# A change to a kernel

A Trainium2 kernel in raw Bass. Each change is traced through the code before it is run; then its result is given, and at the end why.

## The inputs

From the reference program:

~~~python
D_MODEL = 2048
BATCH = 1
SEQ = 256
DEPTH = 2
CHUNK = 64
HEAD_DIM = 64
N_Q_HEADS = 16
N_KV_HEADS = 2
GQA_GROUP = N_Q_HEADS // N_KV_HEADS
ATTN_WIDTH = N_Q_HEADS * HEAD_DIM
KV_WIDTH = N_KV_HEADS * HEAD_DIM
WINDOW = 128
WINDOW_CHUNKS = WINDOW // CHUNK
CONV_CH = D_MODEL - ATTN_WIDTH
CONV_WIDTH = 31
SHORT_CONV_WIDTH = 3
SHORT_CONV_CH = D_MODEL
EVEN_IN = 2 * CONV_CH + ATTN_WIDTH + 2 * KV_WIDTH
ODD_IN = 3 * SHORT_CONV_CH
D_FF = -(-8 * D_MODEL // (3 * 256)) * 256
N_EVEN = (DEPTH + 1) // 2
N_ODD = DEPTH // 2
RMS_EPS = 1e-6
LN_EPS = 1e-5
MASK_VALUE = -1e30
kernel_name = 'hybrid_conformer_swa_shortconv_encoder'
_drawn_inputs = setup_inputs
def setup_inputs(seed: int = 0) -> dict:
    key = jax.random.key(seed)
    ks = jax.random.split(key, 20)
    f32 = jnp.float32
    res_scale = (2.0 * DEPTH) ** -0.5
    def nrm(k, shape, s):
        return jax.random.normal(k, shape, f32) * s
    return {
        'x': jax.random.normal(ks[0], (BATCH, SEQ, D_MODEL), f32),
        'mix_norm_g': 1.0 + nrm(ks[1], (DEPTH, D_MODEL), 0.02),
        'ffn_norm_g': 1.0 + nrm(ks[2], (DEPTH, D_MODEL), 0.02),
        'hy_w_in': nrm(ks[3], (N_EVEN, D_MODEL, EVEN_IN), D_MODEL ** -0.5),
        'hy_w_out': nrm(ks[4], (N_EVEN, D_MODEL, D_MODEL), D_MODEL ** -0.5 * res_scale),
        'conv_dw_w': nrm(ks[5], (N_EVEN, CONV_WIDTH, CONV_CH), CONV_WIDTH ** -0.5),
        'conv_dw_b': nrm(ks[6], (N_EVEN, CONV_CH), 0.02),
        'conv_ln_g': 1.0 + nrm(ks[7], (N_EVEN, CONV_CH), 0.02),
        'conv_ln_b': nrm(ks[8], (N_EVEN, CONV_CH), 0.02),
        'q_norm_g': 1.0 + nrm(ks[9], (N_EVEN, HEAD_DIM), 0.02),
        'k_norm_g': 1.0 + nrm(ks[10], (N_EVEN, HEAD_DIM), 0.02),
        'attn_sinks': nrm(ks[11], (N_EVEN, N_Q_HEADS), 1.0),
        'sc_w_in': nrm(ks[12], (N_ODD, D_MODEL, ODD_IN), D_MODEL ** -0.5),
        'sc_conv_w': nrm(ks[13], (N_ODD, SHORT_CONV_WIDTH, SHORT_CONV_CH), SHORT_CONV_WIDTH ** -0.5),
        'sc_w_out': nrm(ks[14], (N_ODD, SHORT_CONV_CH, D_MODEL), SHORT_CONV_CH ** -0.5 * res_scale),
        'ffn_w_gate': nrm(ks[15], (DEPTH, D_MODEL, D_FF), D_MODEL ** -0.5),
        'ffn_w_up': nrm(ks[16], (DEPTH, D_MODEL, D_FF), D_MODEL ** -0.5),
        'ffn_w_down': nrm(ks[17], (DEPTH, D_FF, D_MODEL), D_FF ** -0.5 * res_scale),
    }
def setup_inputs(seed=0):
    import zlib
    import numpy as np
    out = dict(_drawn_inputs(seed))
    spreads = {}
    factors = {'mix_norm_g': 3.378,
     'ffn_norm_g': 4.727,
     'conv_dw_b': 4.867,
     'conv_ln_g': 8.0,
     'conv_ln_b': 8.0,
     'q_norm_g': 8.0,
     'k_norm_g': 8.0,
     'attn_sinks': 3.106}
    for name, (base, spread) in spreads.items():
        noise = np.random.default_rng([zlib.crc32(name.encode()), seed]).standard_normal(out[name].shape)
        drawn = base * np.exp(spread * noise) if base else spread * noise
        out[name] = __import__('jax').numpy.asarray(drawn.astype(out[name].dtype))
    for name, factor in factors.items():
        out[name] = (out[name] * factor).astype(out[name].dtype)
    return out
~~~

## The kernel

This version passes the check below. Parts that the changes do not touch are left out, as marked.

~~~python
from contextlib import ExitStack
import concourse.bass as bass
from concourse import mybir
F32 = mybir.dt.float32
F32R = mybir.dt.float32r
ALU = mybir.AluOpType
ACT = mybir.ActivationFunctionType
AX_X = mybir.AxisListType.X
P = 128
NB = 512
RING = 4
SLOT_K = 2
RMS_EPS = 1e-6
LN_EPS = 1e-5
def ds(start, size):
    return bass.ds(start, size)
# ... lines 17 to 23 left out
        self.highs = {}
        self.lows = {}
# ... lines 26 to 36 left out
        self.highs[name] = len(self.highs)
        if low:
            self.lows[name] = len(self.lows)
def encoder_kernel(nc, x_in, w_in, w_out, sc_in, sc_out, w_gate, w_up, w_down, cols_in, tables_in, out):
    SEQ, D = x_in.shape
    FF = w_gate.shape[2]
    DEPTH = w_gate.shape[0]
    TT = SEQ // P
    KD = D // P
    KF = FF // P
    NJ = D // NB
    NF = FF // NB
    BK = NB // P
    CHUNK, HD, HQ, HKV = 64, 64, 16, 2
    GQ = HQ // HKV
    AW = HQ * HD
    CC = D - AW
    KC = CC // P
    TAPS = 31
    PAD = TAPS - 1
    KVW = HKV * HD
    assert TT == 2 and DEPTH == 2 and KVW == P and CC == 2 * NB and AW == 2 * NB
    SD = KD // SLOT_K
    SF = KF // SLOT_K
    SH = SD // 2
# ... lines 62 to 75 left out
    plan.job("g0", 1, KD)
    plan.job("a0", 0, KD)
    plan.job("kv", 1, KD)
# ... lines 79 to 84 left out
    for nb in range(NJ):
        plan.job(("attn_out", 0, nb), nb % 2, KC // 2)
    for nb in range(NJ):
        plan.job(("attn_out", 1, nb), nb % 2, KC // 2)
# ... lines 89 to 105 left out
    for q in range(KC // 2):
        plan.split(("ln", q))
    for nb in range(NJ):
# ... lines 109 to 118 left out
        for nb in range(NJ):
# ... lines 120 to 133 left out
    for nb in range(NJ):
# ... lines 135 to 139 left out
    JOB, GROUP, HIGH, LOW, SLOTS = plan.jobs, plan.groups, plan.highs, plan.lows, plan.slots
    assert SLOTS % RING == 0
    assert all(JOB[("gate", la, 0)][0] % RING == 0 for la in range(DEPTH)) and JOB[("cg", 0)][0] % RING == 0
    with ExitStack() as ctx:
        def sb(name, shape, dt=F32, stack=ctx):
            return stack.enter_context(nc.sbuf_tensor(name, shape, dt))
# ... lines 146 to 150 left out
        w_raw = sb("w_raw", [P, RING, SLOT_K, NB])
        w_hi = sb("w_hi", [P, RING, SLOT_K, NB], F32R)
        w_lo = sb("w_lo", [P, RING, SLOT_K, NB], F32R)
# ... lines 154 to 157 left out
        mixed = sb("mixed", [P, TT, NB])
        gated = sb("gated", [P, TT, NB])
        scaled = sb("scaled", [P, TT, BK, P])
        junk = sb("junk", [P, NB])
        sumsq = sb("sumsq", [P, TT, NJ])
        meansq = sb("meansq", [P, TT])
# ... lines 164 to 169 stand in the diff
            uT = sb("uT", [P, KC, PAD + SEQ], F32, early)
            cv = sb("cv", [P, KC, SEQ], F32, early)
            products = sb("products", [P, 4, SEQ], F32, early)
            qT = sb("qT", [P, GQ, SEQ], F32, early)
            kT = sb("kT", [P, HKV, SEQ], F32, early)
            kv_tok = sb("kv_tok", [P, TT, 2 * KVW], F32, early)
# ... lines 176 to 179 left out
            ln_r = sb("ln_r", [P, SEQ], F32, early)
            ln_t = sb("ln_t", [P, SEQ], F32, early)
# ... lines 182 to 195 left out
        with ExitStack() as late:
            zT_hi = sb("zT_hi", [P, KD, SEQ], F32R, late)
            zT_lo = sb("zT_lo", [P, KD, SEQ], F32R, late)
            bg_tok = sb("bg_tok", [P, TT, NB], F32, late)
            cT = sb("cT", [P, BK, 2 + SEQ], F32, late)
# ... lines 201 to 216 stand in the diff
        conv_acc = pairs[2][0]
        heads_acc = pairs[2][1]
        x_loaded = [sem(f"x_loaded{b}") for b in range(NJ)]
# ... lines 220 to 232 left out
        meansq_ready = sem("meansq_ready")
        root_ready = sem("root_ready")
        rstd_ready = sem("rstd_ready")
# ... lines 236 to 245 left out
        tap_done = sem("tap_done")
        product_ready = sem("product_ready")
        pool_tap_done = sem("pool_tap_done")
# ... lines 249 to 256 left out
        act_step = sem("act_step")
# ... lines 258 to 262 left out
        def blk(b):
            return slice(b * NB, (b + 1) * NB)
# ... lines 265 to 268 left out
        def _(sp):
# ... lines 270 to 272 left out
            def load_slot(s, source, cols_n=NB):
                r = s % RING
                sp.dma_start(w_raw[:, r, :, 0:cols_n], source).then_inc(w_loaded[r], 16)
            def load_job(s0, w, k0, slots, start, per=0, rep=0, cols_n=NB, swap=False):
                view = w.rearrange("(k p) n -> p k n", p=P)[:, :, ds(start, cols_n)]
                for q in ([1, 0] if swap else [0, 1]) + list(range(2, slots)):
                    k = k0 + SLOT_K * q
                    if swap and q == 1:
                        place_free(s0, per, rep)
# ... lines 282 to 294 stand in the diff
            for nb in range(NJ):
                load_job(JOB[("conv_out", nb)][0], w_out, 0, SH, nb * NB)
            def ffn(layer):
                s0 = JOB[("gate", layer, 0)][0]
                with sp.Fori(1, NF + 1) as n:
                    i = n - 1
                    load_job(s0, w_gate[layer], 0, SD, i * NB, 2 * SD, i)
                    load_job(s0 + SD, w_up[layer], 0, SD, i * NB, 2 * SD, i)
                for nb in range(NJ):
                    load_job(JOB[("down", layer, nb)][0], w_down[layer], 0, SF, nb * NB)
            ffn(0)
            s0 = JOB[("cg", 0)][0]
            with sp.Fori(1, NJ + 1) as n:
                j = n - 1
                load_job(s0, sc_in, 0, SD, j * NB + D, 3 * SD, j)
                load_job(s0 + SD, sc_in, 0, SD, j * NB + 2 * D, 3 * SD, j)
                load_job(s0 + 2 * SD, sc_in, 0, SD, j * NB, 3 * SD, j, swap=True)
            for nb in range(NJ):
                load_job(JOB[("sc_out", nb)][0], sc_out, 0, SD, nb * NB)
            ffn(1)
            for nb in range(NJ):
                _, pair, uses = JOB[("down", 1, nb)]
# ... lines 317 to 321 left out
        def _(pool):
            nc.gpsimd.memset(ones[:, :], 1.0 / CC).then_inc(ones_ready, 1)
# ... lines 324 to 327 left out
            def add_taps(a, b):
                for n in range(a, min(b, len(pool_taps))):
                    c, k = pool_taps[n]
                    if k == 0:
# ... lines 332 to 338 stand in the diff
            for s in range(1, first_ffn, 2):
                low(s, s % RING)
# ... lines 341 to 345 left out
        def _(pe):
            def slots(job, q0, q1, hi, lo, k0=0, per=0, rep=0, pair_per=0, n=NB, last=None):
                s0, pair, uses = JOB[job]
# ... lines 349 to 351 left out
                for q in range(q0, q1):
# ... lines 353 to 355 left out
                    for kk in range(SLOT_K):
                        k = k0 + SLOT_K * q + kk
                        first, end = (q == 0 and kk == 0), (q == last - 1 and kk == SLOT_K - 1)
                        for t in range(TT):
                            o = pairs[pair][t][:, 0:n]
                            nc.tensor.matmul(o, hi[:, k, tok(t)], w_hi[:, r, kk, 0:n], start=first, stop=False)
# ... lines 362 to 374 left out
            def x_transposes(norm, b):
                for t in range(TT):
                    transposes(("x", norm, b, t),
                               [xs[:, t, b * NB + k * P:b * NB + (k + 1) * P] for k in range(BK)])
            def x_split(norm, b):
                pe.wait_ge(lo_ready, LOW[("x", norm, b, TT - 1)] + 1)
            def read_out(job, per=0, rep=0):
                _, pair, uses = JOB[job]
                pe.wait_ge(pair_read[pair], uses + 1 + per * rep)
            def block_transposes(name, source, per=0, rep=0):
# ... lines 385 to 393 stand in the diff
                pe.wait_ge(qk_normed, 2 + g)
                for t in range(TT):
# ... lines 396 to 413 left out
            def value_products(hh, r):
# ... lines 415 to 419 left out
                for m in range(per):
                    j = per * r + m
                    for c in range(kb):
                        at = (m * kb + c) * P
                        mm = nc.tensor.matmul(heads_acc[:, j * HD:(j + 1) * HD],
                                              gated[:, (P_BEFORE[hh] + r) % 2, at:at + P],
                                              kv_tok[:, c, KVW + g * HD:KVW + (g + 1) * HD],
# ... lines 427 to 439 left out
                    pe.wait_ge(o_ready, 2 * g + t + 1)
                    transposes(("o", g, t), [mixed[:, t, k * P:(k + 1) * P] for k in range(4)])
# ... lines 442 to 447 stand in the diff
            block_transposes(("u", 0), mixed)
            slots("kv", 4, SD, xT_hi, xT_lo, n=2 * KVW)
# ... lines 450 to 471 left out
            def attn_out(g, nb, q0, q1):
                slots(("attn_out", g, nb), q0, q1, mT_hi, mT_lo, k0=KC + KC // 2 * g, last=2)
# ... lines 474 to 488 left out
            heads_transposes(1)
            heads_split(1)
# ... lines 491 to 500 stand in the diff
            for c in range(KC):
                if c % 2 == 0:
                    pe.wait_ge(ln_sq_ready, c // 2 + 1)
                mm = nc.tensor.matmul(tbank[b][:, 0:SEQ], ones[:, :], ln_sq[:, c, :], start=(c == 0), stop=(c == KC - 1))
# ... lines 505 to 586 left out
        def _(act):
            steps = [0]
            def link(ins):
                steps[0] += 1
                ins.then_inc(act_step, 1)
                act.wait_ge(act_step, steps[0])
            def highs(s_from, s_to, per=0, rep=0):
                for s in range(s_from, min(s_to, SLOTS)):
                    r = s % RING
                    act.wait_ge(w_loaded[r], 16 * (s // RING + 1) + (16 * per // RING) * rep)
                    if s >= RING:
                        act.wait_ge(w_used, s - RING + 1 + per * rep)
                    nc.scalar.activation(w_hi[:, r, :, :], w_raw[:, r, :, :], ACT.Copy).then_inc(w_hi_ready, 1)
            def job_done(job, per=0, rep=0, slots=SD):
                s0, pair, _ = JOB[job]
                act.wait_ge(w_used, s0 + slots + per * rep)
                return pair
            def high_of_scaled(name, dest, k, t, per=0, rep=0, bank_per=0, scaled_t=None):
                _, b, uses = GROUP[name]
                act.wait_ge(t_read[b], uses + 1 + bank_per * rep)
                nc.scalar.activation(dest[:, k, tok(t)], scaled[:, t, :, :], ACT.Copy).then_inc(hi_ready, 1)
# ... lines 608 to 610 left out
            def high_of_group(name, dest, k, t, per=0, rep=0):
                n, b, _ = GROUP[name]
                act.wait_ge(t_ready, n + 1 + per * rep)
                nc.scalar.activation(dest[:, k, tok(t)], bank4(b), ACT.Copy).then_inc(hi_ready, 1)
            def copy_group(name, dest):
                n, b, _ = GROUP[name]
                act.wait_ge(t_ready, n + 1)
                src = tbank[b][:, :]
                if len(dest.shape) == 3:
                    src = src.rearrange("p (k n) -> p k n", n=dest.shape[2])
                nc.scalar.activation(dest, src, ACT.Copy).then_inc(t_read[b], 1)
            def x_squares(b, count):
                for t in range(TT):
                    link(nc.scalar.activation(junk[:, :], xs[:, t, blk(b)], ACT.Square,
                                              accum_out=sumsq[:, t, b:b + 1]))
                if b == NJ - 1:
                    nc.scalar.activation(junk[:, :], xs[:, 0, blk(b)], ACT.Copy).then_inc(sumsq_ready, 1)
            def norm_root(norm):
                act.wait_ge(meansq_ready, norm + 1)
                nc.scalar.activation(root[:, :], meansq[:, :], ACT.Sqrt).then_inc(root_ready, 1)
            def read_pair(job, func, dest, width=NB, per=0, rep=0):
                pair = job_done(job, per, rep)
                for t in range(TT):
                    ins = nc.scalar.activation(dest[:, t, 0:width], pairs[pair][t][:, 0:width], func,
                                               scale=rstd[:, t:t + 1])
                ins.then_inc(pair_read[pair], 1)
            act.dma_start(tables[:, :], tables_in).then_inc(tables_loaded, 16)
            act.dma_start(cols[:, :], cols_in).then_inc(cols_loaded, 16)
            for b in range(NJ):
                x_highs(0, b)
                highs(b, b + 1)
            for b in range(NJ):
                act.wait_ge(x_loaded[b], 16)
                x_squares(b, 0)
            norm_root(0)
            def read_by_other(job):
                _, pair, uses = JOB[job]
                act.wait_ge(pair_read[pair], uses + 1)
            def tap_products(a, b):
                for n in range(a, min(b, len(pool_taps))):
                    c, k = pool_taps[n]
                    u, w = uT[:, c, k:k + SEQ], col(DWW + c * TAPS + k)
                    if k == 0:
                        nc.scalar.activation(cv[:, c, :], u, ACT.Identity, bias=col(DWB + c),
# ... lines 655 to 661 stand in the diff
                    highs(s, s + 1)
                    tap_products(products_by(s - 1), products_by(s))
            def root_of(n):
                act.wait_ge(qk_ms_ready, n + 1)
                nc.scalar.activation(qk_r[n][:, :, :], qk_ms[n][:, :, :], ACT.Sqrt).then_inc(qk_root_ready, 1)
            def query_squares(g):
                part = q_tok[:, :, g * NB:(g + 1) * NB]
                _, pair, uses = JOB[f"q{g}"]
# ... lines 670 to 685 left out
            def heads_highs(g):
                for t in range(TT):
                    high_of_group(("o", g, t), mT_hi, slice(KC + 4 * g, KC + 4 * g + 4), t)
            def query_copies(g):
                for t in range(TT):
                    copy_group(("qT", g, t), qT[:, 4 * g:4 * g + 4, tok(t)])
            highs(4, 11)
            act.wait_ge(rstd_ready, 1)
            read_pair("g0", ACT.Sigmoid, gated)
            kv0, q00, g10, a10, q10 = (JOB[n][0] for n in ("kv", "q0", "g1", "a1", "q1"))
            ao0, ao1, co0 = JOB[("attn_out", 0, 0)][0], JOB[("attn_out", 1, 0)][0], JOB[("conv_out", 0)][0]
            highs(11, kv0 + 7)
            act.wait_ge(pad_ready, 1)
# ... lines 699 to 703 left out
            highs_and_taps(kv0 + 7, q00 + 3)
            read_pair("kv", ACT.Copy, kv_tok, 2 * KVW)
            highs_and_taps(q00 + 3, q00 + 6)
            root_of(0)
            highs_and_taps(q00 + 6, g10 + 1)
            copy_group("kT", kT[:, :, :].rearrange("p g n -> p (g n)"))
            highs_and_taps(g10 + 1, g10 + 3)
            read_pair("q0", ACT.Copy, q_tok[:, :, 0:NB])
            query_squares(0)
            highs_and_taps(g10 + 3, g10 + 4)
            root_of(1)
            highs_and_taps(g10 + 4, g10 + 7)
            query_copies(0)
            highs_and_taps(g10 + 7, a10 + 1)
            exps(0)
            highs_and_taps(a10 + 1, a10 + 3)
            exps(1)
            highs_and_taps(a10 + 3, a10 + 5)
            prob_copies(0)
            highs_and_taps(a10 + 5, a10 + 7)
# ... lines 724 to 727 left out
            highs_and_taps(a10 + 7, q10 + 2)
# ... lines 729 to 735 left out
            highs_and_taps(q10 + 7, ao0 + 3)
            read_pair("q1", ACT.Copy, q_tok[:, :, NB:2 * NB])
            query_squares(1)
            highs_and_taps(ao0 + 3, ao0 + 5)
            root_of(2)
            highs_and_taps(ao0 + 5, ao0 + 7)
            query_copies(1)
            highs_and_taps(ao0 + 7, ao1 + 1)
            exps(2)
            highs_and_taps(ao1 + 1, ao1 + 2)
            exps(3)
            read_by_other("a1")
            highs_and_taps(ao1 + 2, ao1 + 4)
            prob_copies(2)
            prob_copies(3)
# ... lines 751 to 762 stand in the diff
                for c in range(2 * q, 2 * q + 2):
                    ins = nc.scalar.activation(cv[:, c, :], cv[:, c, :], ACT.Silu,
                                               bias=col(LNB + c), scale=col(LNG + c))
# ... lines 766 to 770 left out
            for nb in range(1, NJ):
                after = s0 + SH * nb + 2
                highs(at, after + 3)
                at = after + 3
                x_highs(1, nb - 1)
                x_squares(nb - 1, 0)
            def first_block(s0, at, norm):
                highs(at, s0 + 7)
                x_highs(norm, NJ - 1)
                x_squares(NJ - 1, 0)
                norm_root(norm)
                highs(s0 + 7, s0 + SD + 3)
                act.wait_ge(rstd_ready, norm + 1)
            def ffn(layer, norm, at, norm_after):
                s0 = JOB[("gate", layer, 0)][0]
                first_block(s0, at, norm)
                read_pair(("gate", layer, 0), ACT.Silu, gated)
                highs(s0 + SD + 3, s0 + 2 * SD + 4)
                with act.Fori(1, NF) as i:
                    highs(s0 + 4, s0 + 7, 2 * SD, i)
                    for t in range(TT):
                        high_of_group(("y", layer, 0, t), yT_hi, ds(BK * (i - 1), BK), t, TT, i - 1)
                    highs(s0 + 7, s0 + SD + 3, 2 * SD, i)
                    act.wait_ge(pair_read[1], JOB[("up", layer, 0)][2] + i)
                    read_pair(("gate", layer, 0), ACT.Silu, gated, NB, 2 * SD, i)
                    highs(s0 + SD + 3, s0 + 2 * SD + 4, 2 * SD, i)
                at = s0 + 2 * SD * NF + 4
                for nb in range(NJ):
                    after = JOB[("down", layer, nb)][0] + 4
                    highs(at, after + 3)
                    at = after + 3
                    if nb == 0:
                        for t in range(TT):
                            high_of_group(("y", layer, NF - 1, t), yT_hi, slice(KF - BK, KF), t)
                    elif norm_after is not None:
                        x_highs(norm_after, nb - 1)
                        x_squares(nb - 1, 0)
                return at
            at = ffn(0, 1, at, 2)
            s0 = JOB[("cg", 0)][0]
            def mixer_block(rep, from_c):
                per = 3 * SD
                if from_c:
                    act.wait_ge(pair_read[1], JOB[("cu", 0)][2] + rep)
                read_pair(("cg", 0), ACT.Copy, gated, NB, per, rep)
                highs(s0 + SD + 3, s0 + 2 * SD + 7, per, rep)
# ... lines 817 to 823 left out
                highs(s0 + 2 * SD + 7, s0 + 3 * SD + 3, per, rep)
                pair = JOB[("bg", 0)][1]
                act.wait_ge(w_used, s0 + 3 * SD + per * rep)
                for t in range(TT):
                    ins = nc.scalar.activation(bg_tok[:, t, :], pairs[pair][t][:, :], ACT.Copy,
                                               scale=rstd[:, t:t + 1])
                ins.then_inc(pair_read[pair], 1)
                highs(s0 + 3 * SD + 3, s0 + 3 * SD + 4, per, rep)
            first_block(s0, at, 2)
            mixer_block(0, False)
            with act.Fori(1, NJ) as j:
                highs(s0 + 4, s0 + 7, 3 * SD, j)
                for t in range(TT):
                    high_of_scaled(("z", 0, t), zT_hi, ds(BK * (j - 1), BK), t, rep=j - 1, bank_per=2)
                highs(s0 + 7, s0 + SD + 3, 3 * SD, j)
                mixer_block(j, True)
            at = s0 + 3 * SD * NJ + 4
            for nb in range(NJ):
                after = JOB[("sc_out", nb)][0] + 4
                highs(at, after + 3)
                at = after + 3
                if nb == 0:
                    for t in range(TT):
                        high_of_scaled(("z", NJ - 1, t), zT_hi, slice(KD - BK, KD), t)
                else:
                    x_highs(3, nb - 1)
                    x_squares(nb - 1, 0)
            at = ffn(1, 3, at, None)
            highs(at, SLOTS)
        @block.vector
        def _(dve):
            steps = [0]
            def link(ins):
                steps[0] += 1
                ins.then_inc(dve_step, 1)
                dve.wait_ge(dve_step, steps[0])
            def lows(s_from, s_to, per=0, rep=0):
                for s in range(s_from + s_from % 2, min(s_to, SLOTS), 2):
                    r = s % RING
                    dve.wait_ge(w_hi_ready, s + 1 + per * rep)
                    nc.vector.tensor_tensor(w_lo[:, r, :, :], w_raw[:, r, :, :],
                                            w_hi[:, r, :, :].bitcast(F32), ALU.subtract).then_inc(w_lo_even, 1)
# ... lines 866 to 868 left out
            def x_split(norm, b):
                for t in range(TT):
# ... lines 871 to 874 left out
                    nc.vector.tensor_tensor(scaled[:, t, :, :], bank4(bank), gain(norm, b),
                                            ALU.mult).then_inc(t_read[bank], 1)
# ... lines 877 to 884 left out
                nc.vector.tensor_tensor(lo[:, k, tok(t)], bank4(b), hi[:, k, tok(t)].bitcast(F32),
                                        ALU.subtract).then_inc(t_read[b], 1)
# ... lines 887 to 894 stand in the diff
                nc.vector.tensor_scalar(meansq[:, :], meansq[:, :], 1.0 / D, RMS_EPS, ALU.mult,
# ... lines 896 to 902 stand in the diff
                dve.wait_ge(w_used, s0 + SD + per * rep)
                for t in range(TT):
                    ins = nc.vector.scalar_tensor_tensor(mixed[:, t, :], pairs[pair][t][:, :], rstd[:, t:t + 1],
                                                         gated[:, t, :], ALU.mult, ALU.mult)
                ins.then_inc(pair_read[pair], 1)
            def add_pair(job, nb, slots):
                s0, pair, _ = JOB[job]
                dve.wait_ge(w_used, s0 + slots)
                for t in range(TT):
                    ins = nc.vector.tensor_tensor(xs[:, t, blk(nb)], pairs[pair][t][:, :], xs[:, t, blk(nb)], ALU.add)
                ins.then_inc(pair_read[pair], 1)
            before = {step: n for n, step in enumerate(dve_taps)}
            def conv_taps(a, b):
                b = min(b, len(dve_taps))
                for n in range(a, b):
                    c, k = dve_taps[n]
                    w = col(DWW + c * TAPS + k)
                    place = acc_place[c]
                    acc = conv_acc[:, place * SEQ:(place + 1) * SEQ]
                    u = uT[:, c, k:k + SEQ]
                    if k == 0:
                        if n >= 2:
                            dve.wait_ge(tap_done, n)
                        nc.vector.tensor_scalar(acc, u, w, col(DWB + c), ALU.mult, ALU.add).then_inc(tap_done, 1)
                    else:
                        dve.wait_ge(tap_done, before[(c, k - 1)] + 1)
                        dest = cv[:, c, :] if k == TAPS - 1 else acc
                        nc.vector.scalar_tensor_tensor(dest, u, w, acc, ALU.mult, ALU.add).then_inc(tap_done, 1)
                return b
            link(nc.vector.memset(uT[:, :, 0:PAD], 0.0))
            nc.vector.memset(junk[:, 0:2], 0.0).then_inc(pad_ready, 1)
            dve.wait_ge(cols_loaded, 16)
            for b in range(NJ):
                x_split(0, b)
                lows(b, b + 1)
            norm_stats(0)
            def read_by_other(job):
                _, pair, uses = JOB[job]
                dve.wait_ge(pair_read[pair], uses + 1)
            def heads_of(x):
                return x.rearrange("p (h d) -> p h d", d=HD)
            def inverse_roots(n):
                ms, r, tmp = (x[n][:, :, :] for x in (qk_ms, qk_r, qk_t))
# ... lines 946 to 952 stand in the diff
                keys = kv_tok[:, :, 0:KVW].rearrange("p t (h d) -> p t h d", d=HD)
                link(nc.vector.tensor_tensor(sq, keys, keys, ALU.mult))
                link(nc.vector.reduce_sum(qk_ms[0][:, :, :], sq, AX_X))
                link(nc.vector.tensor_scalar(k_gain[:, :], col(KG, HD), HD ** -0.5, None, ALU.mult))
                link(nc.vector.tensor_tensor(k_gain[:, :], k_gain[:, :], col(QG, HD), ALU.mult))
                inverse_roots(0)
                for t in range(TT):
                    ins = nc.vector.tensor_tensor(keys[:, t, :, :], keys[:, t, :, :],
                                                  qk_r[0][:, t, :].unsqueeze(2).to_broadcast([P, HKV, HD]), ALU.mult)
                link(ins)
                for t in range(TT):
                    for w in range(2):
                        ins = nc.vector.tensor_tensor(k_twice[:, t, :, w, :], keys[:, t, :, :],
                                                      k_gain[:, :].unsqueeze(1).to_broadcast([P, HKV, HD]), ALU.mult)
                ins.then_inc(qk_normed, 1)
            def query_norms(g):
# ... lines 969 to 971 left out
                link(ins)
                inverse_roots(1 + g)
                for t in range(TT):
                    q3 = heads_of(q_tok[:, t, g * NB:(g + 1) * NB])
                    ins = nc.vector.tensor_tensor(q3, q3, qk_r[1 + g][:, t, :].unsqueeze(2).to_broadcast([P, GQ, HD]),
                                                  ALU.mult)
                ins.then_inc(qk_normed, 1)
            def score_rows(hh):
# ... lines 980 to 983 left out
                for r in range(4):
                    n, b, _ = GROUP[("sc", hh, r)]
                    dve.wait_ge(t_ready, n + 1)
                    for m in range(2):
                        j = 2 * (2 * (r // 2) + m) + r % 2
                        slope = 2.0 ** (-8.0 * (g * GQ + j + 1) / HQ)
                        ins = nc.vector.scalar_tensor_tensor(scores[t][:, j, 0:keys], dist[t], -slope,
                                                             tbank[b][:, m * SEQ:m * SEQ + keys], ALU.mult, ALU.add)
# ... lines 992 to 996 left out
                link(nc.vector.reduce_max(top[:, t, :], scores[t][:, :, 0:keys], AX_X))
                link(nc.vector.tensor_tensor(top[:, t, :], top[:, t, :], sink, ALU.max))
                link(nc.vector.tensor_scalar(neg_top[:, t, :], top[:, t, :], -1.0, None, ALU.mult))
                nc.vector.tensor_tensor(sink_d[:, t, :], sink, neg_top[:, t, :], ALU.add).then_inc(top_ready, 1)
            def heads_out(hh):
                t = hh % 2
                dve.wait_ge(p_ready, hh + 1)
                link(nc.vector.tensor_tensor(rden[:, t, :], den[:, t, :], sink_e[:, t, :], ALU.add))
                link(nc.vector.reciprocal(rden[:, t, :], rden[:, t, :]))
                dve.wait_ge(pv_done, P_BEFORE[hh] + P_GROUPS[hh])
                nc.vector.tensor_tensor(heads_of(mixed[:, t, :]), heads_of(heads_acc[:, :]),
                                        rden[:, t, :].unsqueeze(2).to_broadcast([P, GQ, HD]),
                                        ALU.mult).then_inc(o_ready, 1)
            def heads_lows(g):
                for t in range(TT):
                    low_of_group(("o", g, t), mT_hi, mT_lo, slice(KC + 4 * g, KC + 4 * g + 4), t)
            def lows_and_taps(s_from, s_to, taps, each, end):
                for s in range(s_from, s_to, 2):
                    lows(s, s + 2)
                    taps = conv_taps(taps, min(taps + each, end))
                return taps
            kv0, q00, g10, a10, q10 = (JOB[n][0] for n in ("kv", "q0", "g1", "a1", "q1"))
            ao0, ao1, co0 = JOB[("attn_out", 0, 0)][0], JOB[("attn_out", 1, 0)][0], JOB[("conv_out", 0)][0]
            lows(4, kv0 + 4)
            read_by_other("g0")
            multiply_pair("a0")
            lows(kv0 + 4, kv0 + 8)
            for t in range(TT):
                _, b, uses = GROUP[("u", 0, t)]
# ... lines 1026 to 1040 stand in the diff
            taps = lows_and_taps(q10 + 2, q10 + 4, taps, 6, EARLY_TAPS)
            read_by_other("g1")
            multiply_pair("a1")
            taps = lows_and_taps(q10 + 4, q10 + 8, taps, 9, EARLY_TAPS)
# ... lines 1045 to 1075 stand in the diff
                nc.vector.tensor_tensor(part, part, tbank[b][:, 0:SEQ].unsqueeze(1).to_broadcast([P, 2, SEQ]),
                                        ALU.subtract).then_inc(cv_centered, 1)
            dve.wait_ge(cv_centered, KC // 2)
            nc.vector.memset(junk[:, 0:2], 0.0).then_inc(t_read[b], 1)
            n, b2, _ = GROUP["var"]
            dve.wait_ge(t_ready, n + 1)
            nc.vector.tensor_scalar(ln_v[:, :], tbank[b2][:, 0:SEQ], LN_EPS, None, ALU.add).then_inc(t_read[b2], 1)
            dve.wait_ge(t_read[b2], GROUP["var"][2] + 1)
# ... lines 1084 to 1090 stand in the diff
                                        ALU.mult).then_inc(ln_scaled, 1)
            for q in range(KC // 2):
                dve.wait_ge(hi_ready, HIGH[("ln", q)] + 1)
                nc.vector.tensor_tensor(mT_lo[:, 2 * q:2 * q + 2, :], cv[:, 2 * q:2 * q + 2, :],
                                        mT_hi[:, 2 * q:2 * q + 2, :].bitcast(F32), ALU.subtract).then_inc(lo_ready, 1)
            s0 = JOB[("conv_out", 0)][0]
            at = s0 + 4
            for nb in range(NJ):
                done = s0 + SH * (nb + 1)
                lows(at, done + 3)
                add_pair(("conv_out", nb), nb, SH)
                at = done + 3
                if nb < NJ - 1:
                    lows(at, done + 5)
                    at = done + 5
                    x_split(1, nb)
            def first_block(s0, at, norm):
                lows(at, s0 + 7)
# ... lines 1109 to 1111 left out
            def ffn(layer, norm, at, norm_after):
                s0 = JOB[("gate", layer, 0)][0]
                at = first_block(s0, at, norm)
                lows(at, s0 + 2 * SD + 3)
                dve.wait_ge(pair_read[0], JOB[("gate", layer, 0)][2] + 1)
                multiply_pair(("up", layer, 0))
                with dve.Fori(1, NF) as i:
                    lows(s0 + 4, s0 + 7, 2 * SD, i)
                    for t in range(TT):
                        low_of_group(("y", layer, 0, t), yT_hi, yT_lo, ds(BK * (i - 1), BK), t, TT, i - 1)
                    lows(s0 + 8, s0 + 2 * SD + 3, 2 * SD, i)
                    dve.wait_ge(pair_read[0], JOB[("gate", layer, 0)][2] + 1 + i)
                    multiply_pair(("up", layer, 0), 2 * SD, i)
                at = s0 + 2 * SD * NF + 4
                for nb in range(NJ):
                    d0 = JOB[("down", layer, nb)][0]
                    lows(at, d0 + 7)
# ... lines 1129 to 1134 left out
                    lows(at, d0 + SF + 3)
# ... lines 1136 to 1139 left out
            s0 = JOB[("cg", 0)][0]
            at = first_block(s0, at, 2)
            nc.vector.memset(cT[:, :, 0:2], 0.0)
            def gate_block(j, rep, k):
                for t in range(TT):
                    n, b, _ = GROUP[("z", j, t)]
                    dve.wait_ge(t_ready, n + 1 + 2 * TT * rep)
                    nc.vector.tensor_tensor(scaled[:, t, :, :], bank4(b), zc[:, :, tok(t)],
                                            ALU.mult).then_inc(t_read[b], 1)
# ... lines 1149 to 1152 left out
            def mixer_block(rep):
                per = 3 * SD
                dve.wait_ge(pair_read[0], JOB[("cg", 0)][2] + 1 + rep)
                multiply_pair(("cu", 0), per, rep)
                lows(s0 + 2 * SD + 4, s0 + 2 * SD + 7, per, rep)
# ... lines 1158 to 1160 left out
                for tap in range(3):
                    for k in range(BK):
                        w = cols[:, ds(SCW + k * 3 + tap + 3 * BK * rep, 1)]
                        src = cT[:, k, tap:tap + SEQ]
                        if tap:
                            dve.wait_ge(c3_done, BK * (tap - 1) + k + 1 + 3 * BK * rep)
                            ins = nc.vector.scalar_tensor_tensor(zc[:, k, :], src, w, zc[:, k, :], ALU.mult, ALU.add)
                        else:
                            ins = nc.vector.tensor_scalar(zc[:, k, :], src, w, None, ALU.mult)
                        ins.then_inc(c3_done, 1)
                lows(s0 + 2 * SD + 8, s0 + 3 * SD + 4, per, rep)
            lows(at, s0 + 2 * SD + 3)
            mixer_block(0)
            with dve.Fori(1, NJ) as j:
                lows(s0 + 4, s0 + 7, 3 * SD, j)
                dve.wait_ge(c3_done, 3 * BK * j)
                gate_block(0, j - 1, ds(BK * (j - 1), BK))
                lows(s0 + 8, s0 + 2 * SD + 3, 3 * SD, j)
                mixer_block(j)
            at = s0 + 3 * SD * NJ + 4
            for nb in range(NJ):
                o0 = JOB[("sc_out", nb)][0]
# ... lines 1183 to 1193 left out
def _columns(np, v):
# ... lines 1195 to 1201 left out
    def taps(a):
# ... lines 1203 to 1238 left out
~~~

## The check

Each version is built for the chip and then run in the instruction-level simulator with its race detector on. The run must end, and the outputs must be finite and agree with the reference within bounds. A version can fail by a data race, a semaphore race, a deadlock, NaN or inf, wrong values, a read of memory that it has not written, or a refusal by the build. The simulator fills memory that was never written with NaN and refuses most reads of bytes that still belong to an earlier tile.

## Change 1, to the kernel above

~~~diff
--- before.py
+++ after.py
@@ -164,6 +164,7 @@
         root = sb("root", [P, TT])
         newton = sb("newton", [P, TT])
         rstd = sb("rstd", [P, TT])
+        idle = sb("idle", [P, TT])
         with ExitStack() as early:
             mT_hi = sb("mT_hi", [P, KD, SEQ], F32R, early)
             mT_lo = sb("mT_lo", [P, KD, SEQ], F32R, early)
@@ -201,16 +202,18 @@
             zc = sb("zc", [P, BK, SEQ], F32, late)
         ln_sq = q_tok[:, :, :].rearrange("p t (c k) -> p (t c) k", k=SEQ)
         q_sq = scaled[:, :, :, :].rearrange("p t k n -> p t (k n)")
-        pool_taps = [(c, k) for c in (0, KC // 2) for k in range(TAPS)]
+        pool_taps = [(c, k) for c in (0, 4, 5) for k in range(TAPS)]
         dve_taps = [(c, k) for k in range(TAPS) for c in (1, 2)] + [(3, k) for k in range(TAPS)]
         EARLY_TAPS = len(dve_taps)
-        dve_taps += [(5, k) for k in range(TAPS)] + [(c, k) for k in range(TAPS) for c in (6, 7)]
+        dve_taps += [(c, k) for k in range(TAPS) for c in (6, 7)]
         FIRST_TAP, SECOND_TAPS = JOB["kv"][0] + 7, JOB["q1"][0] + 7
         def products_by(s):
             if s < SECOND_TAPS:
                 return max(0, min(s - FIRST_TAP + 1, TAPS))
-            return TAPS + min(2 * (s - SECOND_TAPS + 1), TAPS)
-        acc_place = {1: 0, 2: 1, 3: 0, 5: 1, 6: 0, 7: 1}
+            return TAPS + min(4 * (s - SECOND_TAPS + 1), 2 * TAPS)
+        def pool_adds(n):
+            return n - n // TAPS
+        acc_place = {1: 0, 2: 1, 3: 0, 6: 0, 7: 1}
         pairs = [[ctx.enter_context(nc.psum_tensor(f"pair{p}_{t}", [P, NB], F32)) for t in range(TT)]
                  for p in range(3)]
         tbank = [ctx.enter_context(nc.psum_tensor(f"tbank{b}", [P, NB], F32)) for b in range(2)]
@@ -282,13 +285,17 @@
                     if not (swap and q == 0):
                         place_free(s0 + q, per, rep)
                     load_slot(s0 + q, view[:, k:k + SLOT_K, :], cols_n)
+            first = w_in.rearrange("(k p) n -> p k n", p=P)
             for b in range(NJ):
                 sp.dma_start(xs[:, :, blk(b)],
                              x_in.rearrange("(t p) n -> p t n", p=P)[:, :, blk(b)]).then_inc(x_loaded[b], 16)
+                if b:
+                    load_slot(b - 1, first[:, SLOT_K * (b - 1):SLOT_K * b, ds(CC, NB)])
             starts = {"g0": CC, "a0": 0, "kv": 2 * CC + AW, "q0": 2 * CC, "g1": CC + NB, "a1": NB,
                       "q1": 2 * CC + NB}
             for name, start in starts.items():
-                load_job(JOB[name][0], w_in, 0, SD, start, cols_n=2 * KVW if name == "kv" else NB)
+                s0, done = JOB[name][0], NJ - 1 if name == "g0" else 0
+                load_job(s0 + done, w_in, SLOT_K * done, SD - done, start, cols_n=2 * KVW if name == "kv" else NB)
             for g in range(HKV):
                 for nb in range(NJ):
                     load_job(JOB[("attn_out", g, nb)][0], w_out, KC + KC // 2 * g, SH // 2, nb * NB)
@@ -332,7 +339,7 @@
                         continue
                     pool.wait_ge(product_ready, n + 1)
                     if k > 1:
-                        pool.wait_ge(pool_tap_done, n - (1 if n > TAPS else 0) - 1)
+                        pool.wait_ge(pool_tap_done, pool_adds(n - 1))
                     nc.gpsimd.tensor_tensor(cv[:, c, :], products[:, n % 4, :], cv[:, c, :],
                                             ALU.add).then_inc(pool_tap_done, 1)
             first_ffn = JOB[("gate", 0, 0)][0]
@@ -385,9 +392,11 @@
                 for t in range(TT):
                     transposes(name + (t,), [source[:, t, k * P:(k + 1) * P] for k in range(BK)], per, rep)
             pe.wait_ge(tables_loaded, 16)
-            for b in range(NJ):
+            def x_arrived(b):
                 pe.wait_ge(x_loaded[b], 16)
                 x_transposes(0, b)
+            x_arrived(0)
+            x_arrived(1)
             def keys_of(t):
                 return P if t == 0 else SEQ
             def query_transposes(g):
@@ -442,6 +451,8 @@
             for b in range(NJ):
                 x_split(0, b)
                 slots("g0", 2 * b, 2 * b + 2, xT_hi, xT_lo, last=SD)
+                if b + 2 < NJ:
+                    x_arrived(b + 2)
             slots("a0", 0, SD, xT_hi, xT_lo)
             slots("kv", 0, 4, xT_hi, xT_lo, n=2 * KVW, last=SD)
             read_out("a0")
@@ -491,10 +502,12 @@
             for nb in range(NJ):
                 attn_out(1, nb, 0, 2)
             pe.wait_ge(ones_ready, 1)
-            pe.wait_ge(tap_done, len(dve_taps))
-            pe.wait_ge(pool_tap_done, len(pool_taps) - 2)
             b = bank_free("mean")
             for c in range(KC):
+                if (c, TAPS - 1) in dve_taps:
+                    pe.wait_ge(tap_done, dve_taps.index((c, TAPS - 1)) + 1)
+                else:
+                    pe.wait_ge(pool_tap_done, pool_adds(pool_taps.index((c, TAPS - 1))))
                 mm = nc.tensor.matmul(tbank[b][:, 0:SEQ], ones[:, :], cv[:, c, :], start=(c == 0), stop=(c == KC - 1))
             mm.then_inc(t_ready, 1)
             b = bank_free("var")
@@ -655,7 +668,7 @@
                                              scale=w).then_inc(product_ready, 1)
                         continue
                     if n >= 5:
-                        act.wait_ge(pool_tap_done, n - 4 - (1 if n - 4 >= TAPS else 0))
+                        act.wait_ge(pool_tap_done, pool_adds(n - 4))
                     nc.scalar.activation(products[:, n % 4, :], u, ACT.Copy, scale=w).then_inc(product_ready, 1)
             def highs_and_taps(s_from, s_to):
                 for s in range(s_from, s_to):
@@ -751,12 +764,17 @@
             heads_highs(1)
             highs_and_taps(ao1 + 4, co0 + 3)
             s0 = co0
+            act.wait_ge(meansq_ready, 1)
+            nc.scalar.activation(idle[:, :], meansq[:, :], ACT.Sqrt).then_inc(act_step, 1)
             for q in range(KC // 2):
                 act.wait_ge(cv_centered, q + 1)
                 nc.scalar.activation(ln_sq[:, 2 * q:2 * q + 2, :], cv[:, 2 * q:2 * q + 2, :],
                                      ACT.Square).then_inc(ln_sq_ready, 1)
             act.wait_ge(ln_v_ready, 1)
             nc.scalar.activation(ln_r[:, :], ln_v[:, :], ACT.Sqrt).then_inc(ln_root_ready, 1)
+            steps[0] += 1
+            act.wait_ge(act_step, steps[0])
+            link(nc.scalar.activation(idle[:, :], meansq[:, :], ACT.Silu))
             highs(s0 + 3, s0 + 4)
             for q in range(KC // 2):
                 act.wait_ge(ln_scaled, q + 1)
@@ -887,8 +905,9 @@
             def newton_root(value, r, tmp):
                 link(nc.vector.reciprocal(r, r))
                 link(nc.vector.tensor_tensor(tmp, r, r, ALU.mult))
-                link(nc.vector.tensor_tensor(tmp, tmp, value, ALU.mult))
-                link(nc.vector.tensor_scalar(tmp, tmp, -0.5, 1.5, ALU.mult, ALU.add))
+                link(nc.vector.scalar_tensor_tensor(tmp, tmp, -0.5, value, ALU.mult, ALU.mult))
+            def newton_step(dest, r, tmp):
+                return nc.vector.scalar_tensor_tensor(dest, tmp, 1.5, r, ALU.add, ALU.mult)
             def norm_stats(norm):
                 dve.wait_ge(sumsq_ready, norm + 1)
                 link(nc.vector.reduce_sum(meansq[:, :], sumsq[:, :, :], AX_X))
@@ -896,7 +915,7 @@
                                         ALU.add).then_inc(meansq_ready, 1)
                 dve.wait_ge(root_ready, norm + 1)
                 newton_root(meansq[:, :], root[:, :], newton[:, :])
-                nc.vector.tensor_tensor(rstd[:, :], root[:, :], newton[:, :], ALU.mult).then_inc(rstd_ready, 1)
+                newton_step(rstd[:, :], root[:, :], newton[:, :]).then_inc(rstd_ready, 1)
                 dve.wait_ge(rstd_ready, norm + 1)
             def multiply_pair(job, per=0, rep=0, bank_per=0):
                 s0, pair, _ = JOB[job]
@@ -946,7 +965,7 @@
                 nc.vector.tensor_scalar(ms, ms, 1.0 / HD, RMS_EPS, ALU.mult, ALU.add).then_inc(qk_ms_ready, 1)
                 dve.wait_ge(qk_root_ready, n + 1)
                 newton_root(ms, r, tmp)
-                link(nc.vector.tensor_tensor(r, r, tmp, ALU.mult))
+                link(newton_step(r, r, tmp))
             def key_norms():
                 read_by_other("kv")
                 sq = k_twice[:, :, :, 0, :]
@@ -1026,15 +1045,15 @@
                 dve.wait_ge(t_read[b], uses + 1)
             taps = lows_and_taps(kv0 + 8, kv0 + 12, 0, 3, EARLY_TAPS)
             key_norms()
-            taps = lows_and_taps(q00 + 4, g10 + 4, taps, 9, EARLY_TAPS)
+            taps = lows_and_taps(q00 + 4, g10 + 4, taps, 6, EARLY_TAPS)
             query_norms(0)
             taps = lows_and_taps(g10 + 4, g10 + 10, taps, 7, EARLY_TAPS)
             score_rows(0)
-            taps = lows_and_taps(g10 + 10, g10 + 12, taps, 3, EARLY_TAPS)
+            taps = lows_and_taps(g10 + 10, g10 + 12, taps, 5, EARLY_TAPS)
             score_rows(1)
-            taps = lows_and_taps(a10 + 4, a10 + 6, taps, 5, EARLY_TAPS)
+            taps = lows_and_taps(a10 + 4, a10 + 6, taps, 9, EARLY_TAPS)
             heads_out(0)
-            taps = lows_and_taps(a10 + 6, a10 + 8, taps, 5, EARLY_TAPS)
+            taps = lows_and_taps(a10 + 6, a10 + 8, taps, 8, EARLY_TAPS)
             heads_out(1)
             taps = lows_and_taps(q10, q10 + 2, taps, 6, EARLY_TAPS)
             heads_lows(0)
@@ -1045,31 +1064,33 @@
             for t in range(TT):
                 _, b, uses = GROUP[("u", 1, t)]
                 dve.wait_ge(t_read[b], uses + 1)
-            taps = lows_and_taps(ao0, ao0 + 4, taps, 9, 999)
+            END = len(dve_taps)
+            taps = lows_and_taps(ao0, ao0 + 4, taps, 7, END)
             query_norms(1)
             lows(ao0 + 4, ao0 + 6)
             add_pair(("attn_out", 0, 0), 0, 2)
             taps = conv_taps(taps, taps + 3)
             lows(ao0 + 6, ao0 + 8)
             add_pair(("attn_out", 0, 1), 1, 2)
+            taps = conv_taps(taps, taps + 3)
             score_rows(2)
             lows(ao1, ao1 + 2)
             add_pair(("attn_out", 0, 2), 2, 2)
             score_rows(3)
             lows(ao1 + 2, ao1 + 4)
             add_pair(("attn_out", 0, 3), 3, 2)
-            taps = conv_taps(taps, taps + 4)
+            taps = conv_taps(taps, taps + 8)
             heads_out(2)
-            taps = conv_taps(taps, taps + 4)
+            taps = conv_taps(taps, taps + 16)
             heads_out(3)
             heads_lows(1)
             for nb in range(NJ):
-                taps = lows_and_taps(ao1 + 4 + 2 * nb, ao1 + 6 + 2 * nb, taps, 6, 999)
+                taps = lows_and_taps(ao1 + 4 + 2 * nb, ao1 + 6 + 2 * nb, taps, 8, END)
                 add_pair(("attn_out", 1, nb), nb, 2)
-            conv_taps(taps, len(dve_taps))
+            conv_taps(taps, END)
             n, b, _ = GROUP["mean"]
             dve.wait_ge(tap_done, len(dve_taps))
-            dve.wait_ge(pool_tap_done, len(pool_taps) - 2)
+            dve.wait_ge(pool_tap_done, pool_adds(len(pool_taps) - 1))
             dve.wait_ge(t_ready, n + 1)
             for q in range(KC // 2):
                 part = cv[:, 2 * q:2 * q + 2, :]
@@ -1084,7 +1105,7 @@
             nc.vector.memset(junk[:, 2:4], 0.0).then_inc(ln_v_ready, 1)
             dve.wait_ge(ln_root_ready, 1)
             newton_root(ln_v[:, :], ln_r[:, :], ln_t[:, :])
-            link(nc.vector.tensor_tensor(ln_r[:, :], ln_r[:, :], ln_t[:, :], ALU.mult))
+            link(newton_step(ln_r[:, :], ln_r[:, :], ln_t[:, :]))
             for q in range(KC // 2):
                 part = cv[:, 2 * q:2 * q + 2, :]
                 nc.vector.tensor_tensor(part, part, ln_r[:, :].unsqueeze(1).to_broadcast([P, 2, SEQ]),
~~~

### Trace

1. The hunks, in order.
 - A new `idle` [P,TT] tile in SBUF.
 - `pool_taps` gains channel block 5. `dve_taps` loses it. `products_by` goes to 4 per slot in the second stage. `pool_adds` is new, and `acc_place` loses 5.
 - SP interleaves the x blocks with weight slots 0 to 2, and `load_job` for g0 starts at slot 3.
 - The Pool wait is rewritten with `pool_adds`.
 - PE now transposes x blocks 0 and 1 first, and blocks 2 and 3 from inside the g0 loop.
 - PE's mean sum waits per channel block (`tap_done`, `pool_tap_done`).
 - The ACT product wait is rewritten. ACT gains two `idle` activations on `act_step`.
 - The DVE Newton step is fused, tap counts per slot change, and `END` replaces 999.

2. `idle` costs 8 bytes a partition, a small growth. ACT issues a Sqrt of `meansq` with `.then_inc(act_step, 1)`, then does `steps[0] += 1; act.wait_ge(act_step, steps[0])`, then links the Silu. With K earlier links, the first raises the count to K+1, the wait asks K+1, and the link asks K+2. Nothing between them uses `link`. `meansq` was written before `meansq_ready` 1, and its next write follows `sumsq_ready` 2, which ACT raises after these waits. No instruction reads `idle`. These bytes are ordered.

3. Pool counts. KC = 8, so 0, 4, 5 are valid blocks and n runs 0 to 92. Only k > 0 increments, so adds through step m number m − m//31, which is `pool_adds(m)`. At n=2 the wait is 1, at n=33 it is 32−1=31, at n=92 it is 91−2=89; each is the add before. ACT reuses `products[n % 4]` after `pool_adds(n - 4)`: n=5 asks 1, n=35 asks 30, n=66 asks 62−2=60. Each covers the last reader of the slot, since a k=0 step does not touch `products`.

4. Does the doubled product rate outrun Pool? From SECOND_TAPS = q10+7, 62 products at 4 a slot end at slot q10+22, before co0+3 = q10+27, so ACT issues all 93. Pool's interleave with its odd slots sits in left-out lines (341 to 345). If Pool adds up to `products_by(s)` after `low(s)`, four buffers suffice; a larger lag could stall. The printed lines leave that open.

5. DVE taps: 62 + 31 + 62 = 155, EARLY_TAPS = 93. Block 6 takes place 0 after block 3, and n=93 has k=0 and waits `tap_done` 93. Block 7 takes place 1 at n=94 and waits 94. Later taps wait on `before[(c, k-1)] + 1`. PE's waits for c=0..7 are pool 30, taps 61, 62, 93, pool 60, pool 90, taps 154, 155. Each is the increment of that block's last step. DVE centres only after 155 and 90, where `pool_adds(92)` = 90.

6. Newton: tmp = r²·(−0.5)·value, then (tmp + 1.5)·r. This equals the old r·(1.5 − 0.5·value·r²). Operands are SBUF fp32 with a scalar immediate, which `score_rows` already uses.

7. SP: for b=1,2,3, `load_slot(b - 1, first[:, 2(b-1):2b, ds(CC, NB)])` fills slots 0, 1, 2 with k 0–5. `load_job(s0 + 3, w_in, 6, 5, CC)` then fills slots 3–7 with k 6–15. The bytes and `w_loaded[r]` counts match the old ones if g0 begins at slot 0, which ACT's `highs(b, b + 1)` followed by `highs(4, 11)` implies. SP does not block before slot 4.

8. PE's new order. Question: can each g0 slot be satisfied before the transposes that now come after it? The loop, by hand:
 - before it: transposes of blocks 0 and 1;
 - b=0: `x_split(0, 0)`, g0 slots 0 and 1, then `x_arrived(2)`;
 - b=1: `x_split(0, 1)`, g0 slots 2 and 3, then `x_arrived(3)`;
 - b=2: `x_split(0, 2)`, slots 4 and 5; b=3 likewise with 6 and 7.

 The group order over the two transpose banks stays x 0, 1, 2, 3, so `t_ready` numbering still matches.

9. The suppliers are unchanged. ACT runs `for b in range(NJ): x_highs(0, b); highs(b, b + 1)`, so the high half of weight slot b is made only after `x_highs(0, b)`. DVE runs `x_split(0, b)` then `lows(b, b + 1)`.
 - Slot 0: needs block 0 transposed. Done.
 - Slot 1: `highs(1, 2)` follows `x_highs(0, 1)`; block 1 was transposed before the loop. Done.
 - Slot 2: `highs(2, 3)` follows `x_highs(0, 2)`; block 2 is transposed at the end of b=0. Done; DVE's `lows(2, 3)` comes after `x_split(0, 2)`, also reachable.
 - Slot 3: `highs(3, 4)` follows `x_highs(0, 3)`, which needs block 3.

10. Follow slot 3. PE at b=1 executes `slots("g0", 2, 4, ...)`, whose matmul reads `w_hi[:, r, kk, 0:n]` at r=3. Its wait is in left-out lines, but the data is produced only by ACT's `highs(3, 4)`, which raises `w_hi_ready` to 4; Pool's low of odd slot 3 likewise needs that high half. The body of `x_highs` is left out too. The helper for scaled groups, `high_of_scaled`, waits `t_read[b]` to `uses + 1`, and DVE raises that in `x_split` on `bank4(bank)`, the PE transpose of that block. Block 3's transposes are issued by `x_arrived(3)`, which PE's program puts after slot 3's matmuls. The Trainium skill's TensorE page says MATMULs start and complete in program order, and only LDWEIGHTS is pulled ahead, so the transposes, which are matmuls, cannot overtake.

11. Is there an escape? DVE stands at `x_split(0, 3)` waiting for `t_ready`, ACT at `x_highs(0, 3)`, PE at slot 3; Pool waits for slot 3's high half. The only other `highs` calls in ACT come after this loop. SP blocks in turn once `place_free` needs slot 3's low half. The old code transposed all four blocks before the loop, so this cycle did not exist. It closes on every schedule, independent of DMA timing.

12. Weighing: the remaining hunks check out, apart from the open Pool interleave of step 4, which would be reached only much later. The PE–DVE–ACT cycle at g0 slot 3 is met first and is certain. The forecast is a hang in the first projection.

Verdict before the run: it deadlocks (chance of passing: 4 in 100).

### Result

The version deadlocked.

~~~text
DeadlockException: Deadlock detected!
simulate(): machine quiescent with 48 timeline(s) still parked — deadlock:
  core 0 I-1022: parked on SemWait { wait: SyncWait { sync_type: semaphore, id: 110, ant_name: Some("w_hi_ready"), wait_mode: sem_ge_imm, wait_value: Some(4), wait_reg: None }, receive_overhead_ns: 35 }
  core 0 I-1467: parked on SemWait { wait: SyncWait { sync_type: semaphore, id: 112, ant_name: Some("w_lo_odd"), wait_mode: sem_ge_imm, wait_value: Some(2), wait_reg: None }, receive_overhead_ns: 29 }
[cut]
~~~

## Trying a fix

Steps 9 to 11 found this: `w_hi_ready` at 4 is slot 3's high half, and `w_lo_odd` at 2 likely its low half. The cut message is consistent with that cycle. A repair can issue `x_arrived(3)` before slot 3's matmuls; one move inside the loop suffices.

~~~diff
--- before.py
+++ after.py
@@ -451,7 +451,7 @@
             for b in range(NJ):
                 x_split(0, b)
-                slots("g0", 2 * b, 2 * b + 2, xT_hi, xT_lo, last=SD)
                 if b + 2 < NJ:
                     x_arrived(b + 2)
+                slots("g0", 2 * b, 2 * b + 2, xT_hi, xT_lo, last=SD)
             slots("a0", 0, SD, xT_hi, xT_lo)
             slots("kv", 0, 4, xT_hi, xT_lo, n=2 * KVW, last=SD)
~~~

Block 2 is now transposed before slots 0 and 1, block 3 before slots 2 and 3. Their transposes need only bank reads by DVE, which rest on weight halves that precede any PE weight use, so the cycle is gone. Group order and counts stay. The remaining risk is the fault the hang may have hidden: Pool's lag behind four products a slot against four `products` buffers, which rests on left-out lines. It is the larger part of the doubt. Chance of passing: 82 in 100.

The patched version passed the check.

The pass confirms that the cycle is gone; the patched version was not run on a chip. It is a cure that keeps the interleaving, but slots 0 and 1 now follow block 2's transposes, and slot 2 also follows block 3's. Leaving `x_arrived(2)` after slot 1 and placing `x_arrived(3)` between slots 2 and 3 would also break the cycle by the same reasoning and would give up less; that form was not run. "need only bank reads by DVE" is false: `x_arrived` also waits for `x_loaded`. The weight halves those bank reads rest on are slot 0's, and they do "precede any PE weight use". Also, `highs` itself waits for no use by PE at slots 0 to 3, since it waits on `w_used` only where `s >= RING`.

## Why change 1 failed

The deciding rule follows from the code: a semaphore wait is met only by an increment that its own waiter does not hold back. The TensorE skill page states that matmuls run in program order, so a chip would hang as well (not run). Before the change all four blocks were transposed ahead of the g0 loop, which kept the order acyclic.

The trace in hindsight. Steps 8 to 11 decided it, and they hold. That `x_highs` waits for DVE's scaled block, that DVE waits on `t_ready`, and that PE waits for the halves rested on left-out lines, and step 10 said so for two of them. Step 4's open doubt, Pool's lag behind the doubled products, was not reached by the failing run. The patched version keeps four products a slot and passed, so the doubt is settled for the simulator.

To carry over. When one engine's work is moved later inside a loop, list for each item it consumes there which producer steps precede that item on the other engines, and check that none needs work now issued after the consumption.
